# A change to a kernel

A Trainium2 kernel in Tile for eight cores. Each change is traced through the code before it is run; then its result is given, and at the end why.

## The inputs

From the reference program:

~~~python
D_MODEL = 1024
BATCH = 1
SEQ = 256
DEPTH = 2
N_MIXERS = 2
N_SSD_LAYERS = (DEPTH + 1) // 2
N_SC_LAYERS = DEPTH // 2
RMS_EPS = 1e-5
D_FF = 2816
SSD_EXPAND = 2
SSD_D_INNER = SSD_EXPAND * D_MODEL
SSD_HEAD_DIM = 64
SSD_N_HEADS = SSD_D_INNER // SSD_HEAD_DIM
SSD_N_GROUPS = 4
SSD_HEADS_PER_GROUP = SSD_N_HEADS // SSD_N_GROUPS
SSD_D_STATE = 128
SSD_CONV_W = 4
SSD_CHUNK = 128
SSD_CONV_DIM = SSD_D_INNER + 2 * SSD_N_GROUPS * SSD_D_STATE
SSD_IN_DIM = SSD_D_INNER + SSD_CONV_DIM + SSD_N_HEADS
SSD_DT_MIN = 1e-3
SSD_DT_MAX = 1e-1
SC_CONV_W = 3
kernel_name = "hybrid_ssd_shortconv_macaron"
_drawn_inputs = setup_float32
def setup_float32(seed: int = 0) -> dict:
    key = jax.random.key(0)
    ks = jax.random.split(key, 20)
    f32 = jnp.float32
    nrm = lambda k, shape, fan_in: jax.random.normal(k, shape, f32) * (fan_in ** -0.5)
    x = jax.random.normal(ks[0], (BATCH, SEQ, D_MODEL), f32)
    norm_w = 1.0 + 0.01 * jax.random.normal(ks[1], (DEPTH, 3, D_MODEL), f32)
    ffn_w_gate = nrm(ks[2], (DEPTH, 2, D_MODEL, D_FF), D_MODEL)
    ffn_w_up = nrm(ks[3], (DEPTH, 2, D_MODEL, D_FF), D_MODEL)
    ffn_w_down = nrm(ks[4], (DEPTH, 2, D_FF, D_MODEL), D_FF)
    ssd_w_in = nrm(ks[5], (N_SSD_LAYERS, D_MODEL, SSD_IN_DIM), D_MODEL)
    ssd_conv_w = nrm(ks[6], (N_SSD_LAYERS, SSD_CONV_W, SSD_CONV_DIM), SSD_CONV_W)
    ssd_conv_b = 0.01 * jax.random.normal(ks[7], (N_SSD_LAYERS, SSD_CONV_DIM), f32)
    dt0 = jnp.exp(jax.random.uniform(ks[8], (N_SSD_LAYERS, SSD_N_HEADS), f32)
                  * (math.log(SSD_DT_MAX) - math.log(SSD_DT_MIN)) + math.log(SSD_DT_MIN))
    ssd_dt_bias = dt0 + jnp.log(-jnp.expm1(-dt0))
    ssd_a_log = jnp.log(jax.random.uniform(ks[9], (N_SSD_LAYERS, SSD_N_HEADS), f32, 1.0, 16.0))
    ssd_d = 1.0 + 0.1 * jax.random.normal(ks[10], (N_SSD_LAYERS, SSD_N_HEADS), f32)
    ssd_norm_w = 1.0 + 0.01 * jax.random.normal(ks[11], (N_SSD_LAYERS, SSD_D_INNER), f32)
    ssd_w_out = nrm(ks[12], (N_SSD_LAYERS, SSD_D_INNER, D_MODEL), SSD_D_INNER)
    sc_w_in = nrm(ks[13], (N_SC_LAYERS, D_MODEL, 3 * D_MODEL), D_MODEL)
    sc_conv_w = nrm(ks[14], (N_SC_LAYERS, SC_CONV_W, D_MODEL), SC_CONV_W)
    sc_w_out = nrm(ks[15], (N_SC_LAYERS, D_MODEL, D_MODEL), D_MODEL)
    final_norm_w = 1.0 + 0.01 * jax.random.normal(ks[16], (D_MODEL,), f32)
    return {"x": x, "norm_w": norm_w, "ffn_w_gate": ffn_w_gate, "ffn_w_up": ffn_w_up,
            "ffn_w_down": ffn_w_down, "ssd_w_in": ssd_w_in, "ssd_conv_w": ssd_conv_w,
            "ssd_conv_b": ssd_conv_b, "ssd_dt_bias": ssd_dt_bias, "ssd_a_log": ssd_a_log,
            "ssd_d": ssd_d, "ssd_norm_w": ssd_norm_w, "ssd_w_out": ssd_w_out,
            "sc_w_in": sc_w_in, "sc_conv_w": sc_conv_w, "sc_w_out": sc_w_out,
            "final_norm_w": final_norm_w}
def setup_float32(seed=0):
    import zlib
    import numpy as np
    out = dict(_drawn_inputs(seed))
    spreads = {}
    factors = {'norm_w': 2.96,
     'ssd_conv_b': 4.222,
     'ssd_norm_w': 21.238,
     'final_norm_w': 32.724,
     'ssd_d': 8.0}
    for name, (base, spread) in spreads.items():
        noise = np.random.default_rng([zlib.crc32(name.encode()), seed]).standard_normal(out[name].shape)
        drawn = base * np.exp(spread * noise) if base else spread * noise
        out[name] = __import__('jax').numpy.asarray(drawn.astype(out[name].dtype))
    for name, factor in factors.items():
        out[name] = (out[name] * factor).astype(out[name].dtype)
    return out
def setup_inputs():
    return {k: jnp.asarray(v).astype(jnp.bfloat16) for k, v in setup_float32(0).items()}
~~~

## The kernel

This version passes the check below. Parts that the changes do not touch are left out, as marked.

~~~python
from concourse import mybir
import concourse.bass as bass
BF = mybir.dt.bfloat16
F32 = mybir.dt.float32
ALU = mybir.AluOpType
ACTF = mybir.ActivationFunctionType
ET = mybir.EngineType
D = 1024
FL = 352
EPS = 1e-5
SHARD = ("core_a", "core_b", "hbm")
def input_shard_spec():
    return {
        "ffn_w_gate": (None, None, None, SHARD),
        "ffn_w_up": (None, None, None, SHARD),
        "ffn_w_down": (None, None, SHARD, None),
        "ssd_w_out": (None, SHARD, None),
        "ssd_norm_w": (None, SHARD),
        "ssd_dt_bias": (None, SHARD),
        "ssd_a_log": (None, SHARD),
        "ssd_d": (None, SHARD),
        "sc_conv_w": (None, None, SHARD),
        "sc_w_out": (None, SHARD, None),
    }
def kernel(tc, ins, outs):
    nc = tc.nc
    with (
        tc.sbuf_pool(name="wts", bufs=1) as wp,
        tc.sbuf_pool(name="cst", bufs=1) as cp,
        tc.sbuf_pool(name="xch", bufs=1) as xp,
        tc.sbuf_pool(name="wrk", bufs=1) as sp,
        tc.psum_pool(name="ps", bufs=1) as pp,
    ):
        K = Kern(tc, nc, ins, outs, wp, cp, xp, sp, pp)
        K.build()
class Kern:
    def __init__(self, tc, nc, ins, outs, wp, cp, xp, sp, pp):
        self.tc, self.nc, self.ins, self.outs = tc, nc, ins, outs
        self.wp, self.cp, self.xp, self.sp, self.pp = wp, cp, xp, sp, pp
    def after(self, inst, anchors):
        for a in anchors:
            self.tc.add_manual_dep(inst.ins, a.ins.name,
                                   mybir.DependencyInfo(mybir.DependencyClass.Sync, mybir.DependencyReason.SCHED_ONLY),
                                   reason="keep the DMA queues free for the exchanges")
    def alloc(self):
        wp, cp = self.wp, self.cp
        self.wf = {}
        for i in range(4):
            self.wf[i] = (wp.tile([128, 8 * FL + 32], BF, name=f"wg{i}"), wp.tile([128, 8 * FL + 32], BF, name=f"wu{i}"),
                          wp.tile([128, 3, D], BF, name=f"wd{i}"))
        self.w_dt = wp.tile([128, 8, 4], BF, name="w_dt")
        self.w_xi = wp.tile([128, 8, 512], BF, name="w_xi")
        self.w_z = wp.tile([128, 8, 256], BF, name="w_z")
        self.w_so = wp.tile([128, 2, D], BF, name="w_so")
        self.w_sc = wp.tile([128, 8, 384], BF, name="w_sc")
        self.w_sco = wp.tile([128, D], BF, name="w_sco")
        self.stage = cp.tile([48, 128], BF, name="stage")
        self.stage2 = cp.tile([21, 128], BF, name="stage2")
        self.brow = cp.tile([128, 512], BF, name="brow")
        self.h4 = cp.tile([128, 3, 4], BF, name="h4")
        self.fw = cp.tile([128, D], BF, name="fw")
        self.xs = {(h, j): cp.tile([128, D], BF, name=f"xs{h}{j}") for h in range(2) for j in range(2)}
        self.xs_n = {0: 0, 1: 0}
    def ffn_pieces(self, i):
        ins, S = self.ins, self.nc.sync
# ... lines 66 to 78 left out
    def loads_early(self):
        nc, ins, xp = self.nc, self.ins, self.xp
        V = nc.vector
        x = ins["x"]
        self.xin = {h: xp.tile([128, D], BF, name=f"x0_{h}") for h in range(2)}
# ... lines 84 to 139 left out
    def loads_rows(self):
        gpl = (self.pid_pl // 2) * 128
        cw, st, P = self.ins["ssd_conv_w"][0], self.stage2, self.nc.gpsimd
        P.dma_start(out=st[0:8, :], in_=cw[:, bass.ds(self.pid_pl * 256, 256)].rearrange("k (c p) -> k c p", p=128))
        P.dma_start(out=st[8:12, :], in_=cw[:, bass.ds(gpl + 2048, 128)])
        P.dma_start(out=st[12:16, :], in_=cw[:, bass.ds(gpl + 2560, 128)])
        P.dma_start(out=st[16:19, :], in_=self.ins["sc_conv_w"][0])
        P.dma_start(out=st[19:21, :], in_=self.ins["ssd_norm_w"].rearrange("a (m p) -> (a m) p", p=128))
    def release(self, key, anchor):
        for p in self.queue.pop(key, []):
            self.after(p(), anchor)
    def consts_early(self):
        nc, cp = self.nc, self.cp
        V, P = nc.vector, nc.gpsimd
        identf = cp.tile([128, 128], F32, name="identf")
        P.memset(identf[:], 0.0)
        P.affine_select(out=identf[:], in_=identf[:], compare_op=ALU.not_equal, fill=1.0,
                        base=0, pattern=[[-1, 128]], channel_multiplier=1)
        self.ones_b = cp.tile([128, 128], BF, name="ones_b")
        V.memset(self.ones_b[:], 1.0)
        self.ones32 = cp.tile([128, 128], F32, name="ones32")
        V.memset(self.ones32[:], 1.0)
        self.mhalf = cp.tile([128, 1], F32, name="mhalf")
        V.memset(self.mhalf[:], -0.5)
        self.ident = cp.tile([128, 128], BF, name="ident")
        self.ident32 = cp.tile([128, 128], F32, name="ident32")
        self.identf = identf
    def consts_ident(self):
        V = self.nc.vector
        V.tensor_copy(self.ident[:], self.identf[:])
        V.tensor_scalar(self.ident32[:], self.identf[:], 32.0, None, ALU.mult)
    def consts_mid(self):
        nc, cp = self.nc, self.cp
        V, P = nc.vector, nc.gpsimd
        self.sel1 = cp.tile([128, 128], BF, name="sel1")
        self.selh = cp.tile([128, 128], BF, name="selh")
        self.selr = cp.tile([128, 128], BF, name="selr")
        for t in (self.sel1, self.selh, self.selr):
            V.memset(t[:], 0.0)
        with nc.allow_low_precision("one-hot sum"):
            V.tensor_reduce(out=self.sel1[:, 0:16], in_=self.ident.rearrange("p (r t) -> p t r", t=16),
                            axis=mybir.AxisListType.X, op=ALU.add)
        V.tensor_scalar(self.selh[:, 0:16], self.sel1[:, 0:16], 0.5, None, ALU.mult)
        V.tensor_copy(self.selr[:, 0:16], self.ident[:, 0:16])
        self.triu = cp.tile([128, 128], F32, name="triu")
        P.memset(self.triu[:], 1.0)
        P.affine_select(out=self.triu[:], in_=self.triu[:], compare_op=ALU.is_ge, fill=0.0,
                        base=0, pattern=[[1, 128]], channel_multiplier=-1)
        self.mneg = cp.tile([128, 128], BF, name="mneg")
        P.memset(self.mneg[:], 0.0)
        P.affine_select(out=self.mneg[:], in_=self.mneg[:], compare_op=ALU.is_ge, fill=-1e30,
                        base=0, pattern=[[1, 128]], channel_multiplier=-1)
        self.xpad = cp.tile([128, 2, 2, 2, 128], BF, name="xpad")
        self.xapad = cp.tile([128, 2, 2, 128], BF, name="xapad")
        P.memset(self.xpad[:], 0.0)
        P.memset(self.xapad[:], 0.0)
    def consts_norm(self):
        nc, cp = self.nc, self.cp
        ps = self.pp.tile([128, 48], BF, name="msc", tag="R1")
        nc.tensor.transpose(ps[:], self.stage[:], self.ident[0:48, 0:48])
        self.cols = cp.tile([128, 48], F32, name="cols")
        nc.vector.tensor_copy(self.cols[:], ps[:])
        self.nw = self.cols.rearrange("p (i k) -> p i k", k=8)
    def consts_cols(self):
        nc, cp = self.nc, self.cp
        V = nc.vector
        ps = self.pp.tile([128, 22], BF, name="msc2", tag="xt0")
        nc.tensor.transpose(ps[:, 0:21], self.stage2[:], self.ident[0:21, 0:21])
        self.cols2 = cp.tile([128, 24], F32, name="cols2")
        V.tensor_copy(self.cols2[:, 0:21], ps[:, 0:21])
        self.cdx = cp.tile([128, 4, 2, 128], BF, name="cdx")
        self.cdb = cp.tile([128, 4, 2, 128], BF, name="cdb")
        self.cds = cp.tile([128, 3, 128], BF, name="cds")
    def diag_x(self, ks):
        for k in ks:
            for c in range(2):
                self.nc.scalar.activation(self.cdx[:, k, c, :], self.ident[:], ACTF.Copy, scale=self.cols2[:, k * 2 + c:k * 2 + c + 1])
    def diag_b(self):
        for k in range(4):
            for c in range(2):
                self.nc.gpsimd.tensor_scalar(self.cdb[:, k, c, :], self.ident[:], self.cols2[:, 8 + 4 * c + k:9 + 4 * c + k], None, ALU.mult)
    def consts_pool(self):
        P, cp = self.nc.gpsimd, self.cp
        idv = self.identf.rearrange("p (a b t) -> p a b t", b=2, t=16)
        self.pairm = cp.tile([128, 128], BF, name="pairmb")
# ... lines 225 to 227 left out
        self.triub = cp.tile([128, 128], BF, name="triub")
        P.tensor_copy(self.triub[:], self.triu[:])
        self.ntriub = cp.tile([128, 128], BF, name="ntriub")
        P.tensor_scalar(self.ntriub[:], self.triu[:], -1.0, None, ALU.mult)
        self.up = cp.tile([128, 4, 3 + 256], BF, name="up")
        P.memset(self.up[:, :, 0:3], 0.0)
        self.cup = cp.tile([128, 2 + 256], BF, name="cup")
        P.memset(self.cup[:, 0:2], 0.0)
    def consts_ssd(self):
        nc, cp = self.nc, self.cp
        V, A = nc.vector, nc.scalar
        self.h4f = cp.tile([128, 3, 4], F32, name="h4f")
        V.tensor_copy(self.h4f[:], self.h4[:])
        self.dh = cp.tile([128, 4], F32, name="dh")
        V.tensor_scalar(self.dh[:], self.h4f[:, 2, :], 0.5, None, ALU.mult)
        self.na = cp.tile([128, 4], F32, name="na")
        A.activation(self.na[:], self.h4f[:, 1, :], ACTF.Exp)
    def consts_late(self):
        for k in range(3):
            self.nc.vector.tensor_scalar(self.cds[:, k, :], self.ident[:], self.cols2[:, 16 + k:17 + k], None, ALU.mult)
    def scale_wso(self):
        for m in range(2):
            w = self.w_so[:, m, :]
            self.nc.gpsimd.tensor_scalar(w, w, self.cols2[:, 19 + m:20 + m], None, ALU.mult)
    def warm(self, n, tag):
        T = self.nc.tensor
        ps = self.pp.tile([128, 128], F32, name="warm", tag=tag)
        for _ in range(n):
            T.matmul(ps[:], self.ones_b[:], self.ones_b[:], start=True, stop=True)
    def T(self, h, i):
        self.T_sq(h, i)
        self.T_pe(h, i)
        self.T_ev(h, i)
    def T_sq(self, h, i):
        if i > 0:
            self.cc.wait_inc(*self.pend_x.pop(h), acquire=[self.xin[h][:]])
        self.sq_act(h)
        self.sq_inv(h)
    def sq_act(self, h):
        nc, sp = self.nc, self.sp
        self.s1 = sp.tile([128, 1], F32, name="ss1", tag=f"ss1{h}")
        j1 = sp.tile([128, D], BF, name="j1", tag="j1")
        nc.scalar.activation(j1[:], self.xin[h][:], ACTF.Square, accum_out=self.s1[:])
    def sq_inv(self, h):
        nc, sp = self.nc, self.sp
        iv = sp.tile([128, 1], F32, name="inv", tag=f"inv{h}")
        st = sp.tile([128, 1], F32, name="sst", tag=f"sst{h}")
        nc.gpsimd.tensor_scalar(st[:], self.s1[:], float(D * EPS), None, ALU.add)
        nc.gpsimd.tensor_tensor(out=iv[:], in0=st[:], in1=self.mhalf[:], op=ALU.pow)
        self.inv[h] = iv
    def T_pe(self, h, i):
        nc, sp, pp = self.nc, self.sp, self.pp
        xin = self.xin[h]
        pz = pp.tile([128, 2, 128], BF, name="xTz_ps", tag="R0")
        p0 = pp.tile([128, 4, 128], BF, name="xT0_ps", tag="xt0")
        p1 = pp.tile([128, 2, 128], BF, name="xT1_ps", tag="xt1")
        for k in range(8):
            out = pz[:, k, :] if k < 2 else p0[:, k - 2, :] if k < 6 else p1[:, k - 6, :]
            nc.tensor.transpose(out, xin[:, k * 128:(k + 1) * 128], self.ident[:])
        self.tp[h] = (pz, p0, p1)
    def T_ev(self, h, i):
        nc, sp, pp = self.nc, self.sp, self.pp
        xin = self.xin[h]
        pz, p0, p1 = self.tp[h]
        xT = sp.tile([128, 8, 128], BF, name="xT", tag=f"xT{h}")
        for k in (0, 2, 4):
            src = pz[:] if k == 0 else p0[:, k - 2:k, :]
            nc.vector.tensor_tensor(out=xT[:, k:k + 2, :], in0=src,
                                    in1=self.nw[:, i, k:k + 2].unsqueeze(2).to_broadcast([128, 2, 128]), op=ALU.mult)
        for k in (6, 7):
            nc.scalar.activation(xT[:, k, :], p1[:, k - 6, :], ACTF.Copy, scale=self.nw[:, i, k:k + 1])
        self.xT[h] = xT
    def IB(self, h):
        self.IB_dg(h)
        self.IB_mm(h)
    def IB_dg(self, h):
        self.dg = self.sp.tile([128, 128], F32, name="dg", tag="dg")
        self.nc.vector.tensor_scalar(self.dg[:], self.ident32[:], self.inv[h][:], None, ALU.mult)
    def IB_mm(self, h):
        nc, sp, pp = self.nc, self.sp, self.pp
        ib = pp.tile([128, 128], F32, name="ib", tag="xt1")
        nc.tensor.matmul(ib[:], self.ones32[:], self.dg[:], start=True, stop=True)
        ibs = sp.tile([128, 128], F32, name="ibs", tag=f"ibs{h}")
        nc.scalar.copy(ibs[:], ib[:])
        self.ib[h] = ibs
    KO = tuple(range(8))
    def proj(self, out, w, c0, xT):
        for j, k in enumerate(self.KO):
            self.nc.tensor.matmul(out, w[:, k, c0:c0 + 128], xT[:, k, :], start=j == 0, stop=j == 7)
    def fproj(self, out, w, c0, xT):
        for j, k in enumerate(self.KO):
            self.nc.tensor.matmul(out, w[:, k * FL + c0:k * FL + c0 + 128], xT[:, k, :], start=j == 0, stop=j == 7)
    def gate(self, h, f):
        gp = self.pp.tile([128, 3, 128], F32, name="gp", tag="X")
        g = self.wf[f][0]
        self.IB_dg(h)
        for k in range(8):
            if k == 6:
                self.IB_mm(h)
            for m in range(3):
                self.nc.tensor.matmul(gp[:, m, :], g[:, k * FL + m * 128:k * FL + m * 128 + 128], self.xT[h][:, k, :],
                                      start=k == 0 and m == 0, stop=k == 7, skip_group_check=True)
        self.gp = gp
    def silu(self, h):
        nc, sp = self.nc, self.sp
        gs = sp.tile([128, 3, 128], F32, name="gs", tag="gs")
        nc.vector.tensor_tensor(out=gs[:], in0=self.gp[:], in1=self.ib[h].unsqueeze(1).to_broadcast([128, 3, 128]), op=ALU.mult)
        sg = sp.tile([128, 3, 128], F32, name="sg", tag="sg")
        nc.scalar.activation(sg[:], gs[:], ACTF.Silu)
        self.sg[h] = sg
    def upp(self, h, f):
        nc, sp, pp = self.nc, self.sp, self.pp
        u = self.wf[f][1]
        u01 = pp.tile([128, 2, 128], F32, name="u01", tag="Y")
        u2 = pp.tile([128, 128], F32, name="u2", tag="D1")
        for m in range(2):
            self.fproj(u01[:, m, :], u, m * 128, self.xT[h])
        self.fproj(u2[:], u, 256, self.xT[h])
        si = sp.tile([128, 3, 128], F32, name="si", tag="si")
        aT = sp.tile([128, 3, 128], BF, name="aT", tag=f"aT{h}")
        V = nc.vector
        V.tensor_tensor(out=si[:, 0:2, :], in0=self.sg[h][:, 0:2, :], in1=self.ib[h].unsqueeze(1).to_broadcast([128, 2, 128]), op=ALU.mult)
        V.tensor_tensor(out=si[:, 2, :], in0=self.sg[h][:, 2, :], in1=self.ib[h][:], op=ALU.mult)
        V.tensor_tensor(out=aT[:, 0:2, :], in0=u01[:], in1=si[:, 0:2, :], op=ALU.mult)
        V.tensor_tensor(out=aT[:, 2, :], in0=u2[:], in1=si[:, 2, :], op=ALU.mult)
        self.aT[h] = aT
    def down(self, h, f, step):
        aT, wd = self.aT[h], self.wf[f][2]
        self.out_mm([(aT[:, 0, :], wd[:, 0, :]), (aT[:, 1, :], wd[:, 1, :]), (aT[0:96, 2, :], wd[0:96, 2, :])])
    def outproj(self, h, step, pairs, extra=None):
        self.out_mm(pairs)
        self.out_ev(h, step, extra)
    def out_mm(self, pairs):
        nc, pp = self.nc, self.pp
        n = len(pairs)
        self.dp = [pp.tile([128, 512], F32, name=f"dp{j}", tag=f"D{j}") for j in range(2)]
        for j in range(2):
            for q, (a, wt) in enumerate(pairs):
                nc.tensor.matmul(self.dp[j][:], a, wt[:, j * 512:(j + 1) * 512], start=q == 0, stop=q == n - 1)
    def out_ev(self, h, step, extra=None):
        nc, sp = self.nc, self.sp
        w = D + (2 if extra is not None else 0)
        pay = sp.tile([128, D + 2], BF, name="pay", tag=f"pay{h}")[:, 0:w]
        last = [nc.vector.tensor_copy(pay[:, 0:512], self.dp[0][:]),
                nc.scalar.copy(pay[:, 512:1024], self.dp[1][:])]
        if extra is not None:
            ex = extra()
            nc.vector.tensor_copy(pay[:, D:D + 1], ex)
            nc.vector.tensor_tensor(out=pay[:, D + 1:D + 2], in0=ex, in1=pay[:, D:D + 1], op=ALU.subtract)
        rv = self.rbuf[step, h]
        s = self.sems.pop()
        inc = self.cc.remote_dma_broadcast_einops(rv[:], pay, remote_sem=s, rearrange="R (S t) f -> S (R t) f")
        self.pend_r[h] = (s, inc)
        self.release(("send", step, h), last)
    def gnorm(self, h):
        nc, sp, pp = self.nc, self.sp, self.pp
        rv = self.rbuf[1, h]
        self.cc.wait_inc(*self.pend_r.pop(h), acquire=[rv[:]])
        pr = pp.tile([128, 1], F32, name="pr", tag="xt1")
        for e in range(2):
            nc.tensor.matmul(pr[:], self.pairm[:], rv[:, D + e:D + e + 1], start=e == 0, stop=e == 1)
        st = sp.tile([128, 1], F32, name="gst", tag=f"gst{h}")
        nc.vector.tensor_scalar(st[:], pr[:], float(512 * EPS), 1.0 / 512, ALU.add, ALU.mult)
        iv = sp.tile([128, 1], F32, name="giv", tag=f"giv{h}")
        nc.gpsimd.tensor_tensor(out=iv[:], in0=st[:], in1=self.mhalf[:], op=ALU.pow)
        self.giv[h] = iv
    def gsel(self, h):
        self.sels[h] = self.sp.tile([128, 128], BF, name="sels", tag=f"sels{h}")
        self.nc.vector.tensor_scalar(self.sels[h][:], self.sel1[:], self.giv[h][:], None, ALU.mult)
    def red(self, h, step):
        self.red_mm(h, step)
        self.red_ev(h, step)
    def red_pre(self, h, full=False):
        nc, pp = self.nc, self.pp
        xo = self.xs[h, self.xs_n[h]]
        rp1 = pp.tile([128, 512], F32, name="rp1", tag="R1")
        nc.tensor.matmul(rp1[:], self.selr[:], xo[:, 512:1024], start=True, stop=False)
        self.pre[h] = rp1
    def red_mm(self, h, step, act=False):
        nc, pp = self.nc, self.pp
        rv = self.rbuf[step, h]
        sel = self.sel1 if step == 4 else self.selh
        if h not in self.pre:
            self.red_pre(h)
        rp0 = pp.tile([128, 512], F32, name="rp0", tag="R0")
        rp1 = self.pre.pop(h)
        if act:
            nc.tensor.matmul(rp0[:], self.selr[:], self.xs[h, self.xs_n[h]][:, 0:512], start=True, stop=False)
        if step == 1:
            sel = self.sels[h]
        else:
            self.cc.wait_inc(*self.pend_r.pop(h), acquire=[rv[:]])
        nc.tensor.matmul(rp0[:], sel[:], rv[:, 0:512], start=not act, stop=True)
        nc.tensor.matmul(rp1[:], sel[:], rv[:, 512:1024], start=False, stop=True)
        self.rp = (rp0, rp1)
    def red_ev(self, h, step, act=False):
        nc, rp = self.nc, self.rp
        j = self.xs_n[h]
        xo, xn = self.xs[h, j], self.xs[h, 1 - j]
        self.xs_n[h] = 1 - j
        if act:
            a = nc.scalar.copy(xn[0:16, 0:512], rp[0][0:16, :])
        else:
            a = nc.vector.tensor_tensor(out=xn[0:16, 0:512], in0=rp[0][0:16, :], in1=xo[0:16, 0:512], op=ALU.add)
        last = [a, nc.scalar.copy(xn[0:16, 512:1024], rp[1][0:16, :])]
        xb = self.gbuf[step, h]
        s = self.sems.pop()
        inc = self.cc.remote_dma_broadcast_einops(xb[:], xn[0:16, :], remote_sem=s, repeat="R t f -> S (R t) f")
        self.pend_x[h] = (s, inc)
        self.xin[h] = xb
        self.release(("gath", step, h), last)
    def s_dt(self, h):
        nc, sp, pp = self.nc, self.sp, self.pp
        T, xT = nc.tensor, self.xT[h]
        dp = pp.tile([128, 4], F32, name="dtp", tag="D1")
        xb = pp.tile([128, 2, 128], F32, name="xb", tag="R0" if h else "X")
        for k in range(8):
            for m in range(2):
                T.matmul(xb[:, m, :], self.w_xi[:, k, 256 + m * 128:384 + m * 128], xT[:, k, :],
                         start=k == 0 and m == 0, stop=k == 7, skip_group_check=True)
            T.matmul(dp[:], xT[:, k, :], self.w_dt[:, k, :], start=k == 0, stop=k == 7)
        self.xb[h], self.dtp[h] = xb, dp
    def s_xz(self, h):
        pp, xT = self.pp, self.xT[h]
        self.xx[h] = pp.tile([128, 2, 128], F32, name="xx", tag="xt0" if h else "Y")
        self.zp[h] = pp.tile([128, 2, 128], F32, name="zp", tag="D0")
        for m in range(2):
            self.proj(self.xx[h][:, m, :], self.w_xi, m * 128, xT)
        for m in range(2):
            self.proj(self.zp[h][:, m, :], self.w_z, m * 128, xT)
    def s_soft(self, h):
        sp, V, A = self.sp, self.nc.vector, self.nc.scalar
        i32 = sp.tile([128, 1], F32, name="i32", tag=f"i32{h}")
        V.tensor_scalar(i32[:], self.inv[h][:], 32.0, None, ALU.mult)
        dv = sp.tile([128, 4], F32, name="dv", tag=f"dv{h}")
        V.scalar_tensor_tensor(out=dv[:], in0=self.dtp[h][:], scalar=i32[:], in1=self.h4f[:, 0, :], op0=ALU.mult, op1=ALU.add)
        na = sp.tile([128, 4], F32, name="nab", tag=f"nab{h}")
        V.scalar_tensor_tensor(out=na[:], in0=dv[:], scalar=-1.0, in1=dv[:], op0=ALU.mult, op1=ALU.min)
        e1 = sp.tile([128, 4], F32, name="e1", tag=f"e1{h}")
        A.activation(e1[:], na[:], ACTF.Exp)
        l1 = sp.tile([128, 4], F32, name="l1", tag=f"l1{h}")
        A.activation(l1[:], e1[:], ACTF.Ln, bias=1.0)
        self.dvv[h], self.l1[h] = dv, l1
    def s_up(self, h, part):
        lo = 3 + h * 128
        src = self.xx[h] if part == 0 else self.xb[h]
        self.nc.vector.tensor_tensor(out=self.up[:, 2 * part:2 * part + 2, lo:lo + 128], in0=src[:],
                                     in1=self.ib[h].unsqueeze(1).to_broadcast([128, 2, 128]), op=ALU.mult)
    def s_dec(self, h):
        sp, V = self.sp, self.nc.vector
        dt = sp.tile([128, 4], F32, name="dt", tag=f"dt{h}")
        V.scalar_tensor_tensor(out=dt[:], in0=self.dvv[h][:], scalar=0.0, in1=self.l1[h][:], op0=ALU.max, op1=ALU.add)
        ac = sp.tile([128, 4], F32, name="ac", tag=f"ac{h}")
        V.scalar_tensor_tensor(out=ac[:], in0=dt[:], scalar=-1.0, in1=self.na[:], op0=ALU.mult, op1=ALU.mult)
        ah = sp.tile([128, 2, 4], BF, name="ah", tag=f"ah{h}")
        V.tensor_copy(ah[:, 0, :], ac[:])
        V.tensor_tensor(out=ah[:, 1, :], in0=ac[:], in1=ah[:, 0, :], op=ALU.subtract)
        hd = sp.tile([128, 4], F32, name="hd", tag=f"hd{h}")
        V.tensor_scalar(hd[:], dt[:], 0.5, None, ALU.mult)
        self.hd[h], self.ah[h] = hd, ah
    def s_zs(self, h):
        zs = self.sp.tile([128, 2, 128], F32, name="zs", tag=("sct1", "si")[h])
        self.nc.vector.tensor_tensor(out=zs[:], in0=self.zp[h][:], in1=self.ib[h].unsqueeze(1).to_broadcast([128, 2, 128]), op=ALU.mult)
        self.zs[h] = zs
    def s_cum(self, h):
        T, ah = self.nc.tensor, self.ah[h]
        ab = self.pp.tile([128, 4, 128], F32, name="ab", tag="D1" if h else "R1")
        for q in range(4):
            for e in range(2):
                T.matmul(ab[:, q, :], ah[:, e, q:q + 1].to_broadcast([128, 128]), self.triub[:],
                         start=q == 0 and e == 0, stop=False, skip_group_check=True)
        self.abp[h] = ab
    def s_E(self):
        self.E = self.sp.tile([128, 4, 128], BF, name="E", tag="E")
        self.nc.scalar.activation(self.E[:], self.abp[1][:], ACTF.Exp)
    def s_mask(self, h):
        T, ab, ah = self.nc.tensor, self.abp[h], self.ah[h]
        for e in range(2):
            T.matmul(ab[:], self.ntriub[:], ah[:, e, :].unsqueeze(2).to_broadcast([128, 4, 128]), start=False, stop=False, skip_group_check=True)
        T.matmul(ab[:], self.ident[:], self.mneg.unsqueeze(1).to_broadcast([128, 4, 128]), start=False, stop=True, skip_group_check=True)
    def s_bc(self, h):
        T, o = self.nc.tensor, h * 128
        bc = self.pp.tile([128, 2, 128], F32, name="bcp", tag="R0" if h else "X")
        for c in range(2):
            for k in range(4):
                T.matmul(bc[:, c, :], self.cdb[:, k, c, :], self.up[:, 2 + c, o + k:o + k + 128], start=k == 0, stop=False)
            T.matmul(bc[:, c, :], self.brow[:, 256 + c * 128:384 + c * 128], self.ones_b[:], start=False, stop=True)
        self.bcp[h] = bc
    def s_xc(self, h):
        T, o = self.nc.tensor, h * 128
        xc = self.pp.tile([128, 256], F32, name="xc", tag="xt0" if h else "Y")
        for c in range(2):
            for k in range(4):
                T.matmul(xc[:, c * 128:(c + 1) * 128], self.up[:, c, o + k:o + k + 128], self.cdx[:, k, c, :],
                         start=(c == 0 and k == 0), stop=False, skip_group_check=True)
        T.matmul(xc[:], self.ones_b[:], self.brow[:, 0:256], start=False, stop=True, skip_group_check=True)
        self.xc[h] = xc
    def s_act(self, h):
        sp, A = self.sp, self.nc.scalar
        self.bt[h] = sp.tile([128, 2, 128], F32, name="bt", tag=f"bt{h}")
        A.activation(self.bt[h][:], self.bcp[h][:], ACTF.Tanh, scale=0.5)
        self.xt[h] = sp.tile([128, 256], F32, name="xt", tag=f"xt{h}")
        A.activation(self.xt[h][:], self.xc[h][:], ACTF.Tanh, scale=0.5)
        self.Lm[h] = sp.tile([128, 4, 128], BF, name="L", tag=f"L{h}")
        A.activation(self.Lm[h][:], self.abp[h][:], ACTF.Exp)
    def s_zt(self, h):
        self.zt[h] = self.sp.tile([128, 2, 128], F32, name="zt", tag=("gs", "sg")[h])
        self.nc.scalar.activation(self.zt[h][:], self.zs[h][:], ACTF.Tanh, scale=0.5)
    def s_x2(self, h):
        sp, V, P = self.sp, self.nc.vector, self.nc.gpsimd
        V.scalar_tensor_tensor(out=self.B2[:, h], in0=self.bt[h][:], scalar=1.0, in1=self.bcp[h][:], op0=ALU.add, op1=ALU.mult)
        x2 = sp.tile([128, 4, 64], F32, name="x2", tag=("j1", "x2")[h])
        V.scalar_tensor_tensor(out=x2.rearrange("p a b -> p (a b)"), in0=self.xt[h][:], scalar=1.0, in1=self.xc[h][:], op0=ALU.add, op1=ALU.mult)
        for e in range(2):
            V.tensor_tensor(out=self.xpad[:, h, :, e, e * 64:e * 64 + 64], in0=x2[:, e::2, :],
                            in1=self.hd[h][:, e::2].unsqueeze(2).to_broadcast([128, 2, 64]), op=ALU.mult)
        xD = sp.tile([128, 4, 64], BF, name="xD", tag=f"xD{h}")
        P.tensor_tensor(out=xD[:], in0=x2[:], in1=self.dh.unsqueeze(2).to_broadcast([128, 4, 64]), op=ALU.mult)
        if h == 0:
            for e in range(2):
                P.tensor_tensor(out=self.xapad[:, :, e, e * 64:e * 64 + 64], in0=self.xpad[:, 0, :, e, e * 64:e * 64 + 64],
                                in1=self.Lm[0][:, e::2, 127:128].to_broadcast([128, 2, 64]), op=ALU.mult)
        self.xD[h] = xD
    def s_score(self, h):
        nc, sp, pp = self.nc, self.sp, self.pp
        V, A, T = nc.vector, nc.scalar, nc.tensor
        nb = 1 + h
        cbp = pp.tile([128, nb, 128], F32, name="cbp", tag="X")
        for b in range(nb):
            T.matmul(cbp[:, b, :], self.B2[:, b, 0, :], self.B2[:, h, 1, :], start=True, stop=True)
        cb = sp.tile([128, nb, 128], BF, name="cb", tag=f"cb{h}")
        A.activation(cb[:], cbp[:], ACTF.Copy, scale=0.25)
        M = sp.tile([128, 4, 128], BF, name="M", tag=f"M{h}")
        V.tensor_tensor(out=M[:], in0=self.Lm[h][:], in1=cb[:, h, :].unsqueeze(1).to_broadcast([128, 4, 128]), op=ALU.mult)
        if h == 1:
            self.Mo = sp.tile([128, 4, 128], BF, name="Mo", tag="Mo")
            V.tensor_tensor(out=self.Mo[:], in0=self.E[:], in1=cb[:, 0, :].unsqueeze(1).to_broadcast([128, 4, 128]), op=ALU.mult)
        self.M[h] = M
    def s_z2(self, h):
        self.z2[h] = self.sp.tile([128, 2, 128], F32, name="z2", tag=f"bt{h}")
        self.nc.vector.scalar_tensor_tensor(out=self.z2[h][:], in0=self.zt[h][:], scalar=1.0, in1=self.zs[h][:], op0=ALU.add, op1=ALU.mult)
    def s_y(self, h):
        nc, sp, pp = self.nc, self.sp, self.pp
        V, T = nc.vector, nc.tensor
        yp = pp.tile([128, 2, 128], F32, name="yp", tag="Y")
        for p in range(2):
            T.matmul(yp[:, p, :], self.xD[h][:, 2 * p:2 * p + 2, :].rearrange("p a b -> p (a b)"), self.ident[:], start=True, stop=False)
            for e in range(2):
                T.matmul(yp[:, p, :], self.xpad[:, h, p, e, :], self.M[h][:, 2 * p + e, :], start=False, stop=h == 0 and e == 1)
            if h == 1:
                for e in range(2):
                    T.matmul(yp[:, p, :], self.xapad[:, p, e, :], self.Mo[:, 2 * p + e, :], start=False, stop=e == 1)
        gT = sp.tile([128, 2, 128], BF, name="gT", tag=f"gT{h}")
        V.scalar_tensor_tensor(out=gT[:], in0=yp[:], scalar=0.5, in1=self.z2[h][:], op0=ALU.mult, op1=ALU.mult)
        gq = sp.tile([128, 2, 128], BF, name="gq", tag=f"gq{h}")
        V.tensor_tensor(out=gq[:], in0=gT[:], in1=gT[:], op=ALU.mult)
        self.gT[h], self.gq[h] = gT, gq
    def ssd5(self, h):
        T = self.nc.tensor
        gT, gq = self.gT[h], self.gq[h]
        def rowsq():
            sq = self.pp.tile([128, 1], F32, name="sq", tag="R0")
            for p in range(2):
                T.matmul(sq[:], gq[:, p, :], self.ones_b[:, 0:1], start=p == 0, stop=p == 1)
            return sq[:]
        self.outproj(h, 1, [(gT[:, p, :], self.w_so[:, p, :]) for p in range(2)], extra=rowsq)
    def SC_a(self, h):
        pp = self.pp
        self.sc12 = pp.tile([128, 2, 128], F32, name="sc12", tag="X")
        self.sc0 = pp.tile([128, 128], F32, name="sc0", tag="Y")
        self.IB_dg(h)
        for k in range(8):
            if k == 6:
                self.IB_mm(h)
            for m in (1, 2, 0):
                out = self.sc0[:] if m == 0 else self.sc12[:, m - 1, :]
                self.nc.tensor.matmul(out, self.w_sc[:, k, m * 128:m * 128 + 128], self.xT[h][:, k, :],
                                      start=k == 0 and m != 2, stop=k == 7, skip_group_check=True)
    def SC_ev(self, h):
        sp, V, ib = self.sp, self.nc.vector, self.ib[h]
        t1 = sp.tile([128, 2, 128], F32, name="sct1", tag="sct1")
        V.tensor_tensor(out=t1[:], in0=self.sc12[:], in1=ib.unsqueeze(1).to_broadcast([128, 2, 128]), op=ALU.mult)
        V.tensor_tensor(out=self.cup[:, 2 + h * 128:2 + h * 128 + 128], in0=t1[:, 0, :], in1=t1[:, 1, :], op=ALU.mult)
        self.bg = sp.tile([128, 128], F32, name="sct0", tag="sct0")
        V.tensor_tensor(out=self.bg[:], in0=self.sc0[:], in1=ib[:], op=ALU.mult)
    def SC_b(self, h, o, i):
        nc, sp, pp = self.nc, self.sp, self.pp
        c0 = h * 128
        vp = pp.tile([128, 128], F32, name="vp", tag="X")
        for k in range(3):
            nc.tensor.matmul(vp[:], self.cds[:, k, :], self.cup[:, c0 + k:c0 + k + 128], start=k == 0, stop=k == 2)
        bv = sp.tile([128, 128], BF, name="bv", tag="bv")
        nc.vector.tensor_tensor(out=bv[:], in0=vp[:], in1=self.bg[:], op=ALU.mult)
        self.out_mm([(bv[:], self.w_sco[:])])
        self.then_T(h, 4, o, i, late=i == 4)
    def final(self, h):
        nc, sp = self.nc, self.sp
        V, P = nc.vector, nc.gpsimd
        xin = self.xin[h]
        C = 576
        self.cc.wait_inc(*self.pend_x.pop(h), acquire=[xin[:]])
        s1 = sp.tile([128, 1], F32, name="ss1", tag=f"ss1{h}")
        s2 = sp.tile([128, 1], F32, name="ss2", tag=f"ss2{h}")
        j1 = sp.tile([128, D], BF, name="j1", tag="j1")
        nc.scalar.activation(j1[:, 0:C], xin[:, 0:C], ACTF.Square, accum_out=s1[:])
        V.scalar_tensor_tensor(out=j1[:, C:], in0=xin[:, C:], scalar=1.0, in1=xin[:, C:],
                               op0=ALU.mult, op1=ALU.mult, accum_out=s2[:])
        xl = sp.tile([128, 8, 128], BF, name="xl", tag="xT0").rearrange("p a b -> p (a b)").bitcast(F32)
        xr = sp.tile([128, 8, 128], BF, name="xr", tag="xT1").rearrange("p a b -> p (a b)").bitcast(F32)
        P.tensor_tensor(out=xr[:, 0:384], in0=xin[:, 640:1024], in1=self.fw[:, 640:1024], op=ALU.mult)
        st = sp.tile([128, 1], F32, name="sst", tag=f"sst{h}")
        V.tensor_scalar(st[:], s1[:], s2[:], float(D * EPS), ALU.add, ALU.add)
        iv = sp.tile([128, 1], F32, name="inv", tag=f"inv{h}")
        P.tensor_tensor(out=iv[:], in0=st[:], in1=self.mhalf[:], op=ALU.pow)
        V.tensor_tensor(out=xl, in0=xin[:, 0:512], in1=self.fw[:, 0:512], op=ALU.mult)
        V.tensor_tensor(out=xr[:, 384:512], in0=xin[:, 512:640], in1=self.fw[:, 512:640], op=ALU.mult)
        y = sp.tile([128, D + 2], BF, name="yo", tag=f"pay{h}")[:, 0:D]
        V.tensor_scalar(y[:, 0:512], xl, iv[:], None, ALU.mult)
        nc.scalar.activation(y[:, 640:1024], xr[:, 0:384], ACTF.Copy, scale=iv[:])
        V.tensor_scalar(y[:, 512:640], xr[:, 384:512], iv[:], None, ALU.mult)
        rows = slice(h * 128, (h + 1) * 128)
        nc.sync.dma_start(out=self.outs[0][0, rows, 0:512], in_=y[:, 0:512])
        (nc.scalar if h else nc.sync).dma_start(out=self.outs[0][0, rows, 512:1024], in_=y[:, 512:1024])
    def build(self):
        tc, nc, xp = self.tc, self.nc, self.xp
        self.rbuf, self.gbuf = {}, {}
        self.xT, self.inv, self.ib, self.sg, self.aT = {}, {}, {}, {}, {}
        self.pend_r, self.pend_x = {}, {}
        self.pre = {}
        self.tp, self.ab, self.L, self.dv = {}, {}, {}, {}
        for n in ("hd ah gT gq xb dtp xx zp dvv l1 zs zt abp bcp xc bt xt Lm xD M z2 giv sels").split():
            setattr(self, n, {})
        shared = []
        for st in range(6):
            for h in range(2):
                w = D + (2 if st == 1 else 0)
                self.rbuf[st, h] = xp.tile([128, w], BF, name=f"rb{st}{h}")
                self.gbuf[st, h] = xp.tile([128, D], BF, name=f"gb{st}{h}")
# ... lines 666 to 672 left out
    def program(self):
        nc = self.nc
        A = nc.scalar
        self.consts_early()
        self.loads_early()
        A.preload_act_table_set("silu_and_others")
        self.warm(22, "X")
        self.consts_norm()
# ... lines 681 to 683 left out
        self.consts_mid()
        self.gate(0, 0)
        self.T(1, 0)
        self.consts_pool()
        self.B2 = self.cp.tile([128, 2, 2, 128], BF, name="B2")
# ... lines 689 to 691 left out
        self.out_ev(0, 0)
        self.gate(1, 0)
        self.red_mm(0, 0)
        self.silu(1)
        self.red_ev(0, 0)
        self.upp(1, 0)
        self.consts_cols()
        self.down(1, 0, 0)
        self.T_sq(0, 1)
        self.out_ev(1, 0)
        self.T_pe(0, 1)
        self.red_pre(1)
        self.T_ev(0, 1)
        self.diag_b()
        A.preload_act_table_set("natural_log_exp_and_others")
        self.consts_ssd()
        self.IB_dg(0)
        self.diag_x((0, 1))
        self.s_dt(0)
        self.IB_mm(0)
        self.red_mm(1, 0)
        self.s_soft(0)
        self.red_ev(1, 0)
        self.s_xz(0)
        self.s_up(0, 1)
        self.s_dec(0)
        self.s_up(0, 0)
        self.s_cum(0)
        self.s_zs(0)
        self.diag_x((2, 3))
        self.T_sq(1, 1)
        self.s_bc(0)
        self.s_xc(0)
        self.s_mask(0)
        self.T_pe(1, 1)
        self.T_ev(1, 1)
        self.s_dt(1)
        self.IB(1)
        self.s_soft(1)
        self.s_xz(1)
        A.preload_act_table_set("exp_and_others")
        self.scale_wso()
        self.s_act(0)
        self.s_zt(0)
        self.s_dec(1)
        self.s_up(1, 1)
        self.s_cum(1)
        self.s_up(1, 0)
        self.s_bc(1)
        self.s_x2(0)
        self.s_score(0)
        self.s_E()
        self.s_z2(0)
        self.s_xc(1)
        self.s_mask(1)
        self.s_zs(1)
        self.s_y(0)
        self.s_act(1)
        self.s_zt(1)
        self.s_x2(1)
        self.ssd5(0)
        self.s_score(1)
        self.s_z2(1)
        self.s_y(1)
        A.preload_act_table_set("silu_and_others")
        self.gnorm(0)
        self.ssd5(1)
        self.gsel(0)
        self.red(0, 1)
        self.gnorm(1)
        self.gsel(1)
        self.T_sq(0, 2)
        self.red(1, 1)
        self.T_pe(0, 2)
        self.T_ev(0, 2)
        self.gate(0, 1)
        self.silu(0)
        self.upp(0, 1)
        self.down(0, 1, 2)
        self.then_T(0, 2, 1, 2)
        self.ffn(1, 1, 2)
        self.consts_late()
# ... lines 774 to 785 left out
        self.ffn(0, 3, 5)
        nc.vector.tensor_scalar(self.fw[:], self.fw[:], 32.0, None, ALU.mult)
        self.ffn(1, 3, 5)
        self.final(0)
        self.red(1, 5)
        self.final(1)
    def ffn(self, h, f, st):
        o = 1 - h
        prev = st - 1 if h == 0 else st
        self.gate(h, f)
        self.red_mm(o, prev)
        self.silu(h)
        self.red_ev(o, prev)
        self.upp(h, f)
        self.down(h, f, st)
        self.then_T(h, st, o, prev + 1)
    def then_T(self, h, st, o, i, late=False):
        if i < 6:
            if late:
                self.out_ev(h, st)
                self.T_sq(o, i)
            else:
                self.T_sq(o, i)
                self.out_ev(h, st)
            self.T_pe(o, i)
            self.red_pre(h)
            self.T_ev(o, i)
        else:
            self.out_ev(h, st)
~~~

## The check

Each version is built for the chip and then run in the instruction-level simulator with its race detector on. The run must end, and the outputs must be finite and agree with the reference within bounds. A version can fail by a data race, a semaphore race, a deadlock, NaN or inf, wrong values, a read of memory that it has not written, or a refusal by the build. The simulator fills memory that was never written with NaN and refuses most reads of bytes that still belong to an earlier tile. Tile gives a tile its slot at its first write; tiles of one tag take their slots in the order in which the code first writes them, while other ready work may be reordered; a deadlock over slots is found when the kernel is built.

## Change 1, to the kernel above

~~~diff
--- before.py
+++ after.py
@@ -213,7 +213,7 @@
     def diag_x(self, ks):
         for k in ks:
             for c in range(2):
-                self.nc.scalar.activation(self.cdx[:, k, c, :], self.ident[:], ACTF.Copy, scale=self.cols2[:, k * 2 + c:k * 2 + c + 1])
+                self.nc.vector.tensor_scalar(self.cdx[:, k, c, :], self.ident[:], self.cols2[:, k * 2 + c:k * 2 + c + 1], None, ALU.mult)
     def diag_b(self):
         for k in range(4):
             for c in range(2):
@@ -248,7 +248,7 @@
     def scale_wso(self):
         for m in range(2):
             w = self.w_so[:, m, :]
-            self.nc.gpsimd.tensor_scalar(w, w, self.cols2[:, 19 + m:20 + m], None, ALU.mult)
+            self.nc.vector.tensor_scalar(w, w, self.cols2[:, 19 + m:20 + m], None, ALU.mult)
     def warm(self, n, tag):
         T = self.nc.tensor
         ps = self.pp.tile([128, 128], F32, name="warm", tag=tag)
@@ -355,15 +355,17 @@
         aT, wd = self.aT[h], self.wf[f][2]
         self.out_mm([(aT[:, 0, :], wd[:, 0, :]), (aT[:, 1, :], wd[:, 1, :]), (aT[0:96, 2, :], wd[0:96, 2, :])])
     def outproj(self, h, step, pairs, extra=None):
-        self.out_mm(pairs)
+        self.out_mm(pairs, extra)
         self.out_ev(h, step, extra)
-    def out_mm(self, pairs):
+    def out_mm(self, pairs, extra=None):
         nc, pp = self.nc, self.pp
         n = len(pairs)
         self.dp = [pp.tile([128, 512], F32, name=f"dp{j}", tag=f"D{j}") for j in range(2)]
         for j in range(2):
             for q, (a, wt) in enumerate(pairs):
                 nc.tensor.matmul(self.dp[j][:], a, wt[:, j * 512:(j + 1) * 512], start=q == 0, stop=q == n - 1)
+            if j == 0 and extra is not None:
+                self.ex = extra()
     def out_ev(self, h, step, extra=None):
         nc, sp = self.nc, self.sp
         w = D + (2 if extra is not None else 0)
@@ -371,7 +373,7 @@
         last = [nc.vector.tensor_copy(pay[:, 0:512], self.dp[0][:]),
                 nc.scalar.copy(pay[:, 512:1024], self.dp[1][:])]
         if extra is not None:
-            ex = extra()
+            ex = self.ex
             nc.vector.tensor_copy(pay[:, D:D + 1], ex)
             nc.vector.tensor_tensor(out=pay[:, D + 1:D + 2], in0=ex, in1=pay[:, D:D + 1], op=ALU.subtract)
         rv = self.rbuf[step, h]
@@ -447,14 +449,15 @@
                          start=k == 0 and m == 0, stop=k == 7, skip_group_check=True)
             T.matmul(dp[:], xT[:, k, :], self.w_dt[:, k, :], start=k == 0, stop=k == 7)
         self.xb[h], self.dtp[h] = xb, dp
-    def s_xz(self, h):
+    def s_x(self, h):
         pp, xT = self.pp, self.xT[h]
         self.xx[h] = pp.tile([128, 2, 128], F32, name="xx", tag="xt0" if h else "Y")
-        self.zp[h] = pp.tile([128, 2, 128], F32, name="zp", tag="D0")
         for m in range(2):
             self.proj(self.xx[h][:, m, :], self.w_xi, m * 128, xT)
+    def s_z(self, h):
+        self.zp[h] = self.pp.tile([128, 2, 128], F32, name="zp", tag="D0")
         for m in range(2):
-            self.proj(self.zp[h][:, m, :], self.w_z, m * 128, xT)
+            self.proj(self.zp[h][:, m, :], self.w_z, m * 128, self.xT[h])
     def s_soft(self, h):
         sp, V, A = self.sp, self.nc.vector, self.nc.scalar
         i32 = sp.tile([128, 1], F32, name="i32", tag=f"i32{h}")
@@ -538,16 +541,18 @@
         V.scalar_tensor_tensor(out=self.B2[:, h], in0=self.bt[h][:], scalar=1.0, in1=self.bcp[h][:], op0=ALU.add, op1=ALU.mult)
         x2 = sp.tile([128, 4, 64], F32, name="x2", tag=("j1", "x2")[h])
         V.scalar_tensor_tensor(out=x2.rearrange("p a b -> p (a b)"), in0=self.xt[h][:], scalar=1.0, in1=self.xc[h][:], op0=ALU.add, op1=ALU.mult)
+        self.x2[h] = x2
+        self.xD[h] = xD = sp.tile([128, 4, 64], BF, name="xD", tag=f"xD{h}")
+        P.tensor_tensor(out=xD[:], in0=x2[:], in1=self.dh.unsqueeze(2).to_broadcast([128, 4, 64]), op=ALU.mult)
+    def s_xp(self, h):
+        V, P = self.nc.vector, self.nc.gpsimd
         for e in range(2):
-            V.tensor_tensor(out=self.xpad[:, h, :, e, e * 64:e * 64 + 64], in0=x2[:, e::2, :],
+            V.tensor_tensor(out=self.xpad[:, h, :, e, e * 64:e * 64 + 64], in0=self.x2[h][:, e::2, :],
                             in1=self.hd[h][:, e::2].unsqueeze(2).to_broadcast([128, 2, 64]), op=ALU.mult)
-        xD = sp.tile([128, 4, 64], BF, name="xD", tag=f"xD{h}")
-        P.tensor_tensor(out=xD[:], in0=x2[:], in1=self.dh.unsqueeze(2).to_broadcast([128, 4, 64]), op=ALU.mult)
         if h == 0:
             for e in range(2):
                 P.tensor_tensor(out=self.xapad[:, :, e, e * 64:e * 64 + 64], in0=self.xpad[:, 0, :, e, e * 64:e * 64 + 64],
                                 in1=self.Lm[0][:, e::2, 127:128].to_broadcast([128, 2, 64]), op=ALU.mult)
-        self.xD[h] = xD
     def s_score(self, h):
         nc, sp, pp = self.nc, self.sp, self.pp
         V, A, T = nc.vector, nc.scalar, nc.tensor
@@ -586,7 +591,7 @@
         T = self.nc.tensor
         gT, gq = self.gT[h], self.gq[h]
         def rowsq():
-            sq = self.pp.tile([128, 1], F32, name="sq", tag="R0")
+            sq = self.pp.tile([128, 1], F32, name="sq", tag="xt1")
             for p in range(2):
                 T.matmul(sq[:], gq[:, p, :], self.ones_b[:, 0:1], start=p == 0, stop=p == 1)
             return sq[:]
@@ -655,7 +660,7 @@
         self.pend_r, self.pend_x = {}, {}
         self.pre = {}
         self.tp, self.ab, self.L, self.dv = {}, {}, {}, {}
-        for n in ("hd ah gT gq xb dtp xx zp dvv l1 zs zt abp bcp xc bt xt Lm xD M z2 giv sels").split():
+        for n in ("hd ah x2 gT gq xb dtp xx zp dvv l1 zs zt abp bcp xc bt xt Lm xD M z2 giv sels").split():
             setattr(self, n, {})
         shared = []
         for st in range(6):
@@ -696,6 +701,7 @@
         self.red_ev(0, 0)
         self.upp(1, 0)
         self.consts_cols()
+        self.diag_x((0, 1))
         self.down(1, 0, 0)
         self.T_sq(0, 1)
         self.out_ev(1, 0)
@@ -706,67 +712,69 @@
         A.preload_act_table_set("natural_log_exp_and_others")
         self.consts_ssd()
         self.IB_dg(0)
-        self.diag_x((0, 1))
         self.s_dt(0)
         self.IB_mm(0)
         self.red_mm(1, 0)
+        self.diag_x((2, 3))
         self.s_soft(0)
         self.red_ev(1, 0)
-        self.s_xz(0)
+        self.s_x(0)
+        self.s_z(0)
         self.s_up(0, 1)
         self.s_dec(0)
         self.s_up(0, 0)
-        self.s_cum(0)
         self.s_zs(0)
-        self.diag_x((2, 3))
         self.T_sq(1, 1)
-        self.s_bc(0)
-        self.s_xc(0)
-        self.s_mask(0)
         self.T_pe(1, 1)
         self.T_ev(1, 1)
         self.s_dt(1)
         self.IB(1)
         self.s_soft(1)
-        self.s_xz(1)
         A.preload_act_table_set("exp_and_others")
+        self.s_cum(0)
+        self.s_bc(0)
+        self.s_xc(0)
+        self.s_mask(0)
         self.scale_wso()
         self.s_act(0)
         self.s_zt(0)
         self.s_dec(1)
         self.s_up(1, 1)
+        self.s_x(1)
+        self.s_x2(0)
+        self.s_score(0)
+        self.s_xp(0)
+        self.s_z2(0)
         self.s_cum(1)
         self.s_up(1, 0)
+        self.s_E()
+        self.s_y(0)
         self.s_bc(1)
-        self.s_x2(0)
-        self.s_score(0)
-        self.s_E()
-        self.s_z2(0)
+        self.s_mask(1)
+        self.ssd5(0)
         self.s_xc(1)
-        self.s_mask(1)
+        self.s_z(1)
+        self.s_act(1)
+        self.s_x2(1)
+        self.s_xp(1)
         self.s_zs(1)
-        self.s_y(0)
-        self.s_act(1)
+        self.s_score(1)
         self.s_zt(1)
-        self.s_x2(1)
-        self.ssd5(0)
-        self.s_score(1)
+        self.gnorm(0)
         self.s_z2(1)
         self.s_y(1)
-        A.preload_act_table_set("silu_and_others")
-        self.gnorm(0)
-        self.ssd5(1)
         self.gsel(0)
         self.red(0, 1)
-        self.gnorm(1)
-        self.gsel(1)
-        self.T_sq(0, 2)
-        self.red(1, 1)
-        self.T_pe(0, 2)
-        self.T_ev(0, 2)
+        A.preload_act_table_set("silu_and_others")
+        self.ssd5(1)
+        self.T(0, 2)
+        self.gate(0, 1)
         self.gate(0, 1)
         self.silu(0)
+        self.gnorm(1)
         self.upp(0, 1)
+        self.gsel(1)
+        self.red(1, 1)
         self.down(0, 1, 2)
         self.then_T(0, 2, 1, 2)
         self.ffn(1, 1, 2)
~~~

### Trace

1. The hunks in order.
   - `diag_x`: ScalarE copies become VectorE `tensor_scalar` on `cdx`, `ident`, `cols2`.
   - `scale_wso`: GpSimd becomes VectorE, in place on `w_so`.
   - `outproj`/`out_mm`/`out_ev`: `extra()` now runs between dp0 and dp1, and its result is kept in `self.ex`.
   - `s_xz` splits into `s_x` (xt0 or Y) and `s_z` (D0).
   - `s_x2` splits; the new `s_xp` writes `xpad` and `xapad`, and `self.x2` is added in `build`.
   - `rowsq`: PSUM tag R0 becomes xt1.
   - `program`: SSD steps are reordered, `gate(0, 1)` is called twice, and `gnorm(1)`, `gsel(1)`, `red(1, 1)` move later.
   Lines of `build` and `program` are partly left out; the reordered region is printed.

2. Engine moves. `tensor_scalar` takes a bf16 SBUF input and an fp32 `[128,1]` pointer scalar; every operand starts at partition 0, so no quadrants differ. `diag_x((0, 1))` now follows `consts_cols()` directly, which writes `cols2[:, 0:21]` and creates `cdx`; columns 0 to 3 are read first, then 4 to 7. `scale_wso` reads columns 19 and 20, also written. The Trainium skill's VectorE page warns about partially overlapping in-place operands; here input and output are the same bytes, element for element. Both moves are legal and give the same values.

3. `self.ex`. `outproj` calls `out_mm(pairs, extra)` and then `out_ev(h, step, extra)`. At j=0 `rowsq` makes `sq` and `self.ex` is set; `out_ev` reads it before any other `outproj`. Other callers pass no `extra` and skip both branches. `gq[h]` is written in `s_y(h)`, ahead of `ssd5(h)` for both halves. No stale name.

4. Tag xt1. Order of first writes: ib from `IB(1)` (read by its copy), sq0 (read in `out_ev(0,1)`), pr0 of `gnorm(0)` (read by `gst`), sq1, p1 of `T(0, 2)`, ib twice from the two gates, pr1 of `gnorm(1)`. Each one's last reader is written before the next first write. In order.

5. Tags R0, R1, X, Y, xt0.
   - R0: `xb[1]`, last read by `s_up(1, 1)`; then `bcp[1]`, last read by `s_x2(1)`; then rp0 of `red(0, 1)`; pz of `T(0, 2)`, read in `T_ev`; rp0 of `red(1, 1)`.
   - R1: rp1 of step 0 ends in `red_ev(1, 0)`; `abp[0]` from `s_cum(0)` to `s_act(0)`; then rp1 of `red(0, 1)` and of `red(1, 1)`.
   - X: `xb[0]` ends in `s_up(0, 1)`; `bcp[0]` ends in `s_x2(0)`; cbp0; cbp1; gp; gp.
   - Y: `xx[0]` ends in `s_up(0, 0)`; `xc[0]` ends in `s_x2(0)`; yp0; yp1; u01.
   - xt0: p0 ends in `T_ev(1, 1)`; `xx[1]` ends in `s_up(1, 0)`; `xc[1]` ends in `s_x2(1)`; p0 of `T(0, 2)`.
   All consistent.

6. Tags D0 and D1. D0: `zp[0]` ends in `s_zs(0)`, dp0 of half 0 ends in `out_ev(0,1)`, `zp[1]` ends in `s_zs(1)`, dp0 of half 1. D1: dtp1 ends in `s_soft(1)`, then `abp[1]` from `s_cum(1)`. Now `ssd5(0)` writes dp1 on D1 while `A.activation(self.Lm[h][:], self.abp[h][:], ACTF.Exp)` of `s_act(1)` stands later in the code. Question: is this a slot cycle?

7. Following the wait: dp1's first matmul needs `abp[1]` released; its accessors are `s_cum(1)`, `s_E`, `s_mask(1)` and the Exp of `s_act(1)`. The Exp needs `s_mask(1)`, which is written before `ssd5(0)`, and a slot of tag `L1`, whose only printed user is this tile. The two Tanh ahead of it need `bcp[1]` (R0) and `xc[1]` (xt0), with SBUF tags bt1 and xt1; `s_xc(1)` needs `up`, `cdx`, `brow` and xt0. Nothing on this path reads dp1, the payload or the exchange. The ScalarE copy of dp1 precedes the Exp in the code, so strict code order on ScalarE would lock, but that copy is not ready and other ready work may be placed ahead of it. The dependency graph has no cycle; it leans on reordering, which leaves some doubt.

8. Reads of `abp[1]`: `s_E` must see only the cumulative part, before the mask. The code order is `s_cum(1)`, `s_E()`, `s_mask(1)`, and the tracked write-after-read holds it. The group stays open with `start` only on its first matmul, and nothing else takes D1 in between. Values are unchanged.

9. SBUF tags. `x2[0]` uses `j1`; its last reader is `s_xp(0)`, and the next `j1` writer is `T_sq(0, 2)`. `z2[0]` on bt0 follows the last `bt[0]` read in `s_x2(0)`; `z2[1]` on bt1 follows `s_x2(1)`. zs1 on `si` ends in `s_z2(1)`, before `upp(0, 1)`. `zt` on `gs` and `sg` ends in `s_z2`, before `silu(0)`. No inversion.

10. Producers before readers. `s_y(0)` reads `xpad[:, 0]`, written by `s_xp(0)`; `s_y(1)` reads `xpad[:, 1]`, `xapad`, `Mo`, all written earlier. `s_score(1)` reads `E` and `B2[:, 0:2]`. `s_xp(0)` reads `Lm[0]` from `s_act(0)` and `hd[0]` from `s_dec(0)`. The convolution of half 1 reads `up` columns 128 to 258; 128 to 130 are half 0's and 131 to 258 come from `s_up(1, *)`. All present.

11. Exchanges. `ssd5(0)` sets `pend_r[0]`, popped by `gnorm(0)`; `red(0, 1)` sets `pend_x[0]`, popped by `T(0, 2)`; `ssd5(1)` sets `pend_r[1]`, popped by `gnorm(1)`; `red(1, 1)` sets `pend_x[1]`, popped in `then_T(0, 2, 1, 2)`. Each still takes one semaphore from `self.sems`, in one order on all cores, and each has its own buffer. `gnorm(0)` comes after the send in the code.

12. The doubled gate. The second call takes a new gp on X after the unread first one; as in `warm`, an unread tile is released after its writers. Its k=0, m=0 matmul has `start=True`, which by the Trainium skill's PSUM page clears the whole bank's written bits, so m=1 and m=2 overwrite instead of adding to the first product. `dg`, `ib` and `ibs0` are rewritten with equal values. Work is wasted, yet `silu(0)` reads a single sum.

13. Activation tables: the last Ln is in `s_soft(1)`, before the exp preload; the last Tanh is in `s_zt(1)`, before the silu preload. Square comes after it, as elsewhere beside silu.

14. Weighing: the doubled gate closes on `start=k == 0 and m == 0`. The riskiest access is dp1 on D1 ahead of the Exp of `abp[1]`; it closes because that Exp depends only on `s_mask(1)`, already written. A pass is forecast, with a slot deadlock as the remaining risk.

Verdict before the run: it passes the check (chance of passing: 75 in 100).

### Result

The version deadlocked.

~~~text
concourse.bass_interp.DeadlockException: Deadlock detected!
Tile dp1_866 (needed by I-872, InstMatmult from kernel.py::366) is waiting for a slot of tag 'D1' of pool 'ps' (bufs=1); all of that tag's slots are held by ab_828.
If the tiles on a line above must be live at the same time, raise bufs= for their tag or give some of them another tag.
Core 0, ins I-873, InstMatmult from kernel.py::366 deadlocked waiting for instruction I-872, InstMatmult from kernel.py::366 to start in instruction I-873
Core 0, ins I-876, InstTensorCopy from kernel.py::374 deadlocked waiting for instruction I-873, InstMatmult from kernel.py::366 to complete in instruction I-876
Core 0, ins I-879, InstRemoteDMABroadcastHostgenTriggerAnt from kernel.py::381 deadlocked waiting for instruction I-876, InstTensorCopy from kernel.py::374 to complete in instruction I-879
Core 0, ins I-880, InstDMACopy from kernel.py::74 deadlocked waiting for instruction I-876, InstTensorCopy from kernel.py::374 to complete in instruction I-880
Core 0, ins I-881, InstDMACopy from kernel.py::74 deadlocked waiting for instruction I-876, InstTensorCopy from kernel.py::374 to complete in instruction I-881
Core 0, ins I-881, InstDMACopy from kernel.py::74 deadlocked waiting for instruction I-880, InstDMACopy from kernel.py::74 to start in instruction I-881
Core 0, ins I-883, InstMatmult from kernel.py::524 deadlocked waiting for instruction I-873, InstMatmult from kernel.py::366 to start in instruction I-883
Core 0, ins I-884, InstMatmult from kernel.py::524 deadlocked waiting for instruction I-883, InstMatmult from kernel.py::524 to start in instruction I-884
Core 0, ins I-885, InstMatmult from kernel.py::524 deadlocked waiting for instruction I-884, InstMatmult from kernel.py::524 to start in instruction I-885
Core 0, ins I-886, InstMatmult from kernel.py::524 deadlocked waiting for instruction I-885, InstMatmult fr
~~~

## Trying a fix

The message says that dp1_866 (I-872, the D1 matmul at line 366) waits for ab_828, the `abp[1]` tile. Its last reader is the Exp in `s_act(1)`. Change 1 put `ssd5(0)` before that Exp. Step 7 missed the TensorE edge: I-883, the line 524 matmul of `s_xc(1)`, waits for I-873 to start. So `xc[1]`, its Tanh and the Exp queued behind that Tanh are stuck; the ScalarE copy I-876 (line 374) also precedes the Exp. The print is cut within the I-886 line. One repair is to read `abp[1]` before dp1. Placing the Exp at the end of `s_mask` does so and leaves `ssd5(0)` early; moving `ssd5(0)` past `s_z(1)` would lock D0 on `zp[1]`. No other printed tag shows this inversion.

~~~diff
--- before.py
+++ after.py
@@ -509,4 +509,6 @@
             T.matmul(ab[:], self.ntriub[:], ah[:, e, :].unsqueeze(2).to_broadcast([128, 4, 128]), start=False, stop=False, skip_group_check=True)
         T.matmul(ab[:], self.ident[:], self.mneg.unsqueeze(1).to_broadcast([128, 4, 128]), start=False, stop=True, skip_group_check=True)
+        self.Lm[h] = self.sp.tile([128, 4, 128], BF, name="L", tag=f"L{h}")
+        self.nc.scalar.activation(self.Lm[h][:], ab[:], ACTF.Exp)
     def s_bc(self, h):
         T, o = self.nc.tensor, h * 128
@@ -532,6 +534,4 @@
         self.xt[h] = sp.tile([128, 256], F32, name="xt", tag=f"xt{h}")
         A.activation(self.xt[h][:], self.xc[h][:], ACTF.Tanh, scale=0.5)
-        self.Lm[h] = sp.tile([128, 4, 128], BF, name="L", tag=f"L{h}")
-        A.activation(self.Lm[h][:], self.abp[h][:], ACTF.Exp)
     def s_zt(self, h):
         self.zt[h] = self.sp.tile([128, 2, 128], F32, name="zt", tag=("gs", "sg")[h])
~~~

Every reader of `abp[1]` now stands before dp1's first write, and the Exp needs only `s_cum(1)` and `s_mask(1)`. Both Exps follow the exp preload, `s_E` still precedes the mask, and no tile is added. A recount of the eight PSUM tags finds no further inversion. The remaining risk is the moved `red(1, 1)`: weights that `upp(0, 1)` reads might be released by its left-out queue entry. A pass is likely. Chance of passing: 80 in 100.

The patched version passed the check.

The run confirms that the patch cures the slot fault for the check: the version builds and its values agree; it was not run on a chip. The printed messages show the slot's holder and the TensorE half of the loop. The ScalarE half is read from the code: the cut print does not tell whether the Exp stood behind the Tanh of `xc[1]` or behind the copy I-876, and the patch puts it ahead of both. The try said too broadly that moving `ssd5(0)` past `s_z(1)` would lock `D0`: that danger exists only while `ssd5(0)` still stands before `s_zs(1)`, the reader of `zp[1]`. Behind both `s_act(1)` and `s_zs(1)`, as in the kernel before the change, neither `D0` nor `D1` is inverted. `ssd5(0)` keeps its early place. Given up is the old order on ScalarE: each half's Exp now precedes its two Tanh in the code, in half 0 too, where nothing called for it. The forecast's worry about the weights of `upp(0, 1)` was a guess at left-out lines; the check found no fault there.

## Why change 1 failed

The deciding rule comes from the message and the code: with one slot, the old tile's last reader must not be queued behind work that needs the new tile. Before the change `s_act(1)` came before `ssd5(0)`, so the Exp had been issued and `D1` was free by the time dp1 was first written.

On a chip. The build stops while the instructions are being ordered, so no program exists and nothing reaches a chip.

The trace in hindsight. Step 7 failed. It found the exact pair, and noted that the copy of dp1 "precedes the Exp in the code, so strict code order on ScalarE would lock", then closed on "other ready work may be placed ahead of it". In this kernel that permission did not hold. Its claim "Nothing on this path reads dp1, the payload or the exchange" covered data only, and "The dependency graph has no cycle" holds only while the queue edges are left out.

Step 14 repeated the closing, "that Exp depends only on `s_mask(1)`". In the patched version the Exp also stands directly behind the mask in the code, ahead of dp1 and of both Tanh. Step 6 asked the right question. Steps 4 and 5 checked last reader before next first write for other tags; the same test on `D1` gives an inversion.

To carry over. When a reordering moves a tile's first write, or the last reader of the tile whose slot it must take, in PSUM or in SBUF, check that this last reader is written earlier; if it is not, follow each engine's code order too, and do not count on the scheduler to hoist the reader.
